# A change to a kernel

A Trainium2 kernel in raw Bass. Each change is traced through the code before it is run; then its result is given, and at the end why.

## The inputs

From the reference program:

~~~python
D_MODEL = 1024
BATCH = 1
SEQ = 512
DEPTH = 2
GRID_W = 64
CTX_LEN = 256
N_MIXERS = 3
N_MOD = 9
EPS = 1e-6
ROPE_BASE = 10000.0
D_FF = 128 * ((8 * D_MODEL + 3 * 128 - 1) // (3 * 128))
MLA_HEADS = D_MODEL // 128
MLA_NOPE = 128
MLA_ROPE = 64
MLA_V = 128
MLA_Q_RANK = 3 * D_MODEL // 8
MLA_KV_RANK = D_MODEL // 4
Q_BLOCK = 128
RET_HEADS = D_MODEL // 256
RET_DK = 256
RET_DV = 512
RET_CHUNK = 128
S5_GROUP = 16
S5_GROUPS = D_MODEL // S5_GROUP
S5_STATE = 64
S5_CHUNK = 128
DT_MIN = 1e-3
DT_MAX = 1e-1
N_MLA = (DEPTH + N_MIXERS - 1) // N_MIXERS
N_RET = (DEPTH + N_MIXERS - 2) // N_MIXERS
N_S5 = (DEPTH + N_MIXERS - 3) // N_MIXERS
kernel_name = 'hybrid_mla_retention_s5_dit'
~~~

The reference program's inputs, by name, type and shape:

~~~text
x: float32 [1, 512, 1024]
c: float32 [1, 1024]
ctx: float32 [1, 256, 1024]
c_ctx: float32 [1024]
ada_w: float32 [2, 1024, 9216]
ada_b: float32 [2, 9216]
norm_g: float32 [2, 3, 1024]
ffn_w_in: float32 [2, 2, 1024, 5632]
ffn_w_out: float32 [2, 2, 2816, 1024]
mla_w_in: float32 [1, 1024, 704]
mla_q_norm: float32 [1, 384]
mla_kv_norm: float32 [1, 256]
mla_w_uq: float32 [1, 384, 1536]
mla_w_ukv: float32 [1, 256, 2048]
mla_q_gain: float32 [1, 192]
mla_k_gain: float32 [1, 192]
mla_w_o: float32 [1, 1024, 1024]
ret_w_in: float32 [1, 1024, 6144]
ret_log1m_gamma: float32 [1, 2, 4]
ret_gn_gain: float32 [1, 2048]
ret_w_o: float32 [1, 2048, 1024]
s5_lam_re: float32 [0, 2, 64, 64]
s5_lam_im: float32 [0, 2, 64, 64]
s5_log_dt: float32 [0, 2, 64]
s5_b_re: float32 [0, 2, 64, 64, 16]
s5_b_im: float32 [0, 2, 64, 64, 16]
s5_c_re: float32 [0, 2, 64, 16, 64]
s5_c_im: float32 [0, 2, 64, 16, 64]
s5_d: float32 [0, 1024]
s5_glu_w: float32 [0, 1024, 2048]
s5_glu_b: float32 [0, 2048]
~~~

## The kernel

This version passes the check below. Parts that the changes do not touch are left out, as marked.

~~~python
from contextlib import ExitStack, contextmanager
import numpy as np
import concourse.bass as bass
from concourse import mybir
F32 = mybir.dt.float32
F32R = mybir.dt.float32r
ACT = mybir.ActivationFunctionType
ALU = mybir.AluOpType
AX_X = mybir.AxisListType.X
P = 128
D = 1024
KD = D // P
S, L = 512, 256
T = S + L
# ... lines 15 to 17 left out
N_MOD = 9
EPS = 1e-6
HEADS, NOPE, ROPE, DV = 8, 128, 64, 128
Q_RANK, KV_RANK = 384, 256
PAIRS = HEADS // 2
# ... lines 23 to 35 left out
HALVES = ((0, L), (L, L))
# ... lines 37 to 39 left out
TILES = [(0, q) for q in (4, 0, 1, 2, 3)] + [(1, q) for q in (0, 1, 2, 3, 4)]
C_BANKS = (2, 5, 6, 7, 1, 4, 0, 3)
C_ORDER = (4, 6, 0, 7, 5, 1, 2, 3)
E_BANKS = ((1, 0), (0, 0), (4, 0), (3, 0), (2, 0), (5, 0), (2, L), (5, L))
Q_HI = 3 * 384
FIRST_CTX = ((2, 0, 5, L), (6, 0, 7, L))
# ... lines 46 to 48 left out
_at = 0
for _name, _n in (("c", KD * 2), ("ada_b", 2 * N_MOD * KD), ("norm_g", 6 * KD * 2), ("q_norm", 3), ("kv_norm", 2),
                  ("qg_nope", 1), ("qg_rope", 1), ("kg_nope", 1), ("kg_rope", 1), ("gn", 16), ("log1m", 8)):
# ... lines 52 to 58 stand in the diff
        self.n, self.i, self.per = {}, None, {}
    def ahead(self, sem, n):
        k = self.n.get(sem.name, 0) + n
# ... lines 62 to 64 left out
    def next(self, sem, n=1):
        v = self.ahead(sem, n)
        self.n[sem.name] = self.n.get(sem.name, 0) + n
        return v
    @contextmanager
    def loop(self, eng, times, per):
        before = dict(self.n)
        self.per = {s.name: v for s, v in per.items()}
        with eng.Fori(0, times) as i:
            self.i = i
            yield i
        took = {k: v - before.get(k, 0) for k, v in self.n.items() if v != before.get(k, 0)}
        assert took == self.per, f"an iteration takes {took}"
        for k, v in took.items():
            self.n[k] = before.get(k, 0) + v * times
        self.i, self.per = None, {}
def build(nc, weights, ada0, ada, c_rows, vecs, consts, x_in, rope_mla, rope_ret, dist_in, out):
    with ExitStack() as ctx:
        def sb(name, shape, dt=F32, where=ctx):
            return where.enter_context(nc.sbuf_tensor(name, shape, dt))
        def sem(name):
            return ctx.enter_context(nc.semaphore(name))
        ps = ctx.enter_context(nc.psum_tensor("ps", [P, 8, 512], F32))
# ... lines 88 to 92 left out
        xn_plain = sb("xn_plain", [P, 2, KD * T])
        raw = sb("raw", [P, 2, UNIT])
        wh = sb("wh", [P, 2, UNIT], F32R)
        wl_mem = ExitStack()
        wl = sb("wl", [P, 2, UNIT], F32R, wl_mem)
        wl_mem.close()
# ... lines 99 to 107 stand in the diff
        coef = sb("coef", [P, 2, KD, 2])
        lg = sb("lg", [P, 7, 8])
        row = sb("row", [P, 3, 2, 2])
        eps = sb("eps", [P, 1])
        table = sb("table", [P, 1])
        def v(name):
            a, b = _cols[name]
            return vec[:, a:b]
# ... lines 116 to 139 left out
        pre_sq = sb("pre_sq", [P, 4, T], F32, pre_mem)
        pre_kv = sb("pre_kv", [P, 4, T], F32, pre_mem)
        pre_mem.close()
        qn = sb("qn", [P, 2, 2, T], F32R, mla_mem)
        kn = sb("kn", [P, 2, 2, T], F32R, mla_mem)
        cs = sb("cs", [P, 2, S], F32, mla_mem)
        sqb = sb("sqb", [P, T], F32, mla_mem)
        nrm = sb("nrm", [P, 3, T], F32, mla_mem)
# ... lines 148 to 159 left out
        far = sb("far", [P, DIST_W - L], F32, ret_mem)
        ret_mem.close()
        dec_flat = dec[:].rearrange("p a t -> p (a t)")
        dec_lat, dec_ctx = dec_flat[:, 0:DIST_W], dec_flat[:, DIST_W:DIST_W + 640]
        xf = [t[:].rearrange("p k t -> p (k t)") for t in (xnh, xnl)]
# ... lines 165 to 173 stand in the diff
        loaded, x_loaded = sem("loaded"), sem("x_loaded")
        raw_full = [sem(f"raw_full{s}") for s in range(2)]
        w_hi = [sem(f"w_hi{s}") for s in range(2)]
        w_ready = [sem(f"w_ready{s}") for s in range(2)]
# ... lines 178 to 186 left out
        dve_step = sem("dve_step")
# ... lines 188 to 192 left out
        y_full, y_added = sem("y_full"), sem("y_added")
        lat_full = sem("lat_full")
        item_full, item_sq, item_ms, item_std = sem("item_full"), sem("item_sq"), sem("item_ms"), sem("item_std")
# ... lines 196 to 201 stand in the diff
        wo_used, heads_full = sem("wo_used"), sem("heads_full")
        q_part, early_hi = sem("q_part"), sem("early_hi")
        o_full, o_hi, o_ready = sem("o_full"), sem("o_hi"), sem("o_ready")
# ... lines 205 to 212 left out
        def two_tiles(bank):
            return ps[:, bank, :].rearrange("p (t e) -> p t e", t=2)
# ... lines 215 to 219 left out
        def _(sp):
            c = Count()
            sp.dma_start(vec[:], vecs).then_inc(loaded, 16)
            sp.dma_start(mats[:], consts[:, 0:N_MATS]).then_inc(loaded, 16)
# ... lines 224 to 230 left out
            with c.loop(sp, (N_UNITS - 2) // 2, {w_ready[0]: 1, w_ready[1]: 1}) as i:
                for s in range(2):
                    sp.wait_ge(w_ready[s], c.next(w_ready[s]))
                    sp.dma_start(raw[:, s, :], weights[bass.ds(i * 2 + (2 + s), 1)].rearrange("u p e -> (u p) e")
                                 ).then_inc(raw_full[s], 16)
            if N_UNITS % 2:
                sp.wait_ge(w_ready[0], c.next(w_ready[0]))
# ... lines 238 to 244 left out
        def _(pool):
# ... lines 246 to 265 left out
            pool.wait_ge(item_full, 5)
            pool.dma_start(wl_plain[:, 1, UNIT - 4 * P:UNIT], consts[:, N_MATS:N_MATS + 4 * P]).then_inc(heads_full, 16)
# ... lines 268 to 274 left out
        def _(pe):
            c = Count()
            mm = nc.tensor.matmul
# ... lines 278 to 281 left out
            def w(s, a, n=P):
                return wh[:, s, a:a + n], wl[:, s, a:a + n]
            def xn(k, a, n):
                return xnh[:, k, a:a + n], xnl[:, k, a:a + n]
            def quarter_sums(bank, at, sq, n_tok, first=True, last=True, mat=ones):
                n = n_tok // 4
                for g in range(4):
                    ins = mm(ps[32 * g:32 * g + 32, bank, at:at + n], mat, sq[:, g * n:g * n + n],
                             start=first, stop=last)
                return ins
            def spread(banks, inv, n_tok, heads=False):
                n = n_tok // 4
                for g in range(4):
                    mat = quarter[:, 2 * g:2 * g + 1].to_broadcast([P, P]) if not heads else by_head[:, g, :]
# ... lines 296 to 329 left out
            def ffn(n_streams, slot, parts=STREAMS, start=False, in_quarters=False):
# ... lines 331 to 359 left out
                def start_ups():
# ... lines 361 to 368 left out
                    def ada_turn(g):
# ... lines 370 to 372 left out
                        for u in range(2):
                            for j in range(2):
                                at = 4 * u + 2 * j
# ... lines 376 to 473 left out
            def project(n_item, lhs, rhs, ks):
                for i, (t0, n) in enumerate(STREAMS):
                    for k in range(ks):
                        ins = three(ps[:, sets[n_item % 3][i], 0:n], lhs(k), rhs(k, t0, n), k == 0, k == ks - 1)
                ins.then_inc(item_full, 1)
            def item_sum(bank, at, sq, first=True, last=True, mat=ones):
                pe.wait_ge(item_sq, c.next(item_sq))
                quarter_sums(bank, at, sq, T, first, last, mat).then_inc(item_ms, 1)
            def item_spread(buf=0, heads=False):
                pe.wait_ge(item_inv, c.next(item_inv))
                spread((6, 7), inv[buf], T, heads).then_inc(item_rms, 1)
# ... lines 485 to 518 left out
            pre(4, s0, 1, 1).then_inc(item_full, 1)
# ... lines 520 to 522 left out
            pe.wait_ge(item_v, c.next(item_v, 3))
            pre(5, s0, 3, 1, range(0, 4))
            item_spread()
            pre(5, s0, 3, 1, range(4, KD)).then_inc(item_full, 1)
            pe.wait_ge(item_ready, c.next(item_ready, 3))
            slot = s1
            def scores(n, hh, q):
                if n >= 2:
                    pe.wait_ge(exp_done, c.next(exp_done))
                b = 2 * (n % 2)
                for i, (t0, n_key) in enumerate(STREAMS if q < 4 else (STREAMS[1],) * 2):
                    bank = ps[:, b + i, 0:n_key]
                    qs = slice(q * P, q * P + P) if q < 4 else slice(S + i * P, S + i * P + P)
                    ks = slice(t0, t0 + n_key)
                    three(bank, (qn[:, 0, hh, qs], qn[:, 1, hh, qs]), (kn[:, 0, hh, ks], kn[:, 1, hh, ks]), True, False)
                    mm(bank, qrr[:, hh, qs], krr[:, 1, ks], start=False, stop=False)
                    ins = mm(bank, qrr[:, hh, qs], krr[:, 0, ks], start=False, stop=True)
                ins.then_inc(s_full, 1)
            def turn(n, hh, q):
                pe.wait_ge(p_done, c.next(p_done))
                if n >= 1:
                    pe.wait_ge(pt_ready, c.next(pt_ready))
                d = 2 * (n % 2)
                if q < 4:
                    for kc in range(6):
                        if kc == 4 and n >= 1:
                            pe.wait_ge(pt_ready, c.next(pt_ready))
# ... lines 550 to 553 left out
                else:
# ... lines 555 to 559 left out
                    if n >= 1:
                        pe.wait_ge(pt_ready, c.next(pt_ready))
            def weigh(hh, part, keys=range(6)):
                bank, at = (6 + hh, L * part) if part < 2 else (7 - hh, 0)
                q0 = L * part
                if part == 2:
                    keys = (4, 5)
                for kc in keys:
                    probs = (ptc[0][:, kc - 4, :], ptc[1][:, kc - 4, :]) if part == 2 else \
                        (pt[0][:, kc, q0:q0 + L], pt[1][:, kc, q0:q0 + L])
                    ins = three(ps[:, bank, at:at + L], (vv[0][:, kc, hh * DV:hh * DV + DV], vv[1][:, kc, hh * DV:hh * DV + DV]),
# ... lines 571 to 574 left out
            def pair(first=False, last=False):
                cq = lambda k, t0, n: (cqn[:, 0, k, t0:t0 + n], cqn[:, 1, k, t0:t0 + n])
                ckv = lambda k, t0, n: (ckvn[:, 0, k, t0:t0 + n], ckvn[:, 1, k, t0:t0 + n])
                def added(n=2):
                    if not first:
# ... lines 580 to 622 stand in the diff
                        for k in range(2):
# ... lines 624 to 640 stand in the diff
                        pe.wait_ge(y_added, c.next(y_added))
                    ins = three(ps[:, O_BANKS[m % 4], :], w((s0, s1)[kk], m * P),
                                (oo[0][:, kk, 0:S], oo[1][:, kk, 0:S]), kk == 0, kk == 1)
                    if kk == 1:
# ... lines 645 to 651 stand in the diff
                        pe.wait_ge(v_ready, c.next(v_ready, 2))
                        pe.wait_ge(item_v, c.next(item_v))
                    turn(n, hh, q)
# ... lines 655 to 660 left out
                    if n == 7:
                        pe.wait_ge(o_ready, c.next(o_ready))
                        weigh(1, 0)
                    if n == 8:
                        pe.wait_ge(w_ready[s0], c.next(w_ready[s0]))
                        pe.wait_ge(o_ready, c.next(o_ready))
                        pe.wait_ge(exp_done, c.next(exp_done))
# ... lines 668 to 670 left out
                pe.wait_ge(pt_ready, c.next(pt_ready, 2))
                weigh(1, 2)
                pe.wait_ge(exp_done, c.next(exp_done))
                project_out(1, 0)
                project_out(3, 0)
                pe.wait_ge(w_ready[s1], c.next(w_ready[s1]))
                pe.wait_ge(o_ready, c.next(o_ready))
                for m, kk in tuple((m, 1) for m in range(4)) + tuple((m, kk) for m in range(4, KD) for kk in range(2)):
                    project_out(m, kk)
                pe.wait_ge(o_ready, c.next(o_ready))
                def project_ctx(m, kk, bank, col):
# ... lines 682 to 685 left out
                    if kk == 1:
                        ins.then_inc(y_full, 1)
# ... lines 688 to 704 left out
                    project_ctx(m, 1, *E_BANKS[m])
                norm_spread(0)
                for m in (2, 3, 6, 7):
# ... lines 708 to 715 stand in the diff
            slot = ffn(2, slot, in_quarters=True)
            slot = ffn(2, slot)
            s0, s1 = slot, 1 - slot
            def values(s, bank, t):
                for tc in (2 * t, 2 * t + 1):
                    at = 256 * (tc % 2)
                    for k in range(KD):
                        ins = three(ps[:, bank, at:at + 256], xn(k, tc * P, P), w(s, k * 256, 256), k == 0, k == KD - 1)
                ins.then_inc(v_full, 1)
# ... lines 725 to 730 left out
            def head(first=False, last=False):
                pe.wait_ge(w_ready[s0], c.next(w_ready[s0]))
# ... lines 733 to 740 left out
                pe.wait_ge(w_ready[s1], c.next(w_ready[s1]))
# ... lines 742 to 758 left out
                pe.wait_ge(w_ready[s0], c.next(w_ready[s0]))
# ... lines 760 to 766 left out
                pe.wait_ge(v_ready, c.next(v_ready))
                values(s0, 6, 2)
                pe.wait_ge(qk_ready, c.next(qk_ready, 2 if first else 3))
                if first:
                    pe.wait_ge(v_ready, c.next(v_ready))
# ... lines 772 to 778 left out
                pe.wait_ge(w_ready[s1], c.next(w_ready[s1]))
# ... lines 780 to 840 left out
        def _(act):
# ... lines 842 to 857 left out
            def sqrt_table():
                fn(table[:], eps[:], ACT.Sqrt)
# ... lines 860 to 865 left out
            def norm_hi(i, m, layer, k, parts=STREAMS):
                t0, n = parts[i]
                act.wait_ge(prod_done, c.next(prod_done))
                fn(xnh[:, m, t0:t0 + n], act_buf[:, m % 2, t0:t0 + n], ACT.Identity,
                   bias=mod_col(layer, 3 * k)[:, m, (t0 == S):(t0 == S) + 1]).then_inc(xn_hi, 1)
# ... lines 871 to 953 left out
            act.wait_ge(dve_step, c.next(dve_step))
            fn(c_col[:, :, 0:2], v("c").rearrange("p (k j) -> p k j", j=2), ACT.Silu).then_inc(c_set, 1)
            fn(lg[:, 0, :], v("log1m"), ACT.Exp).then_inc(lg_step, 1)
# ... lines 957 to 959 left out
            def ada_copy(g):
# ... lines 961 to 963 left out
                fn(ada_rows[:].rearrange("p u e -> p (u e)"), ps[:, 2, :], ACT.Copy).then_inc(ada0_row, 1)
# ... lines 965 to 969 left out
            def first_part(q):
# ... lines 971 to 973 left out
                fn(wh[:, 0, a:a + UNIT // 4], raw[:, 0, a:a + UNIT // 4], ACT.Copy).then_inc(w0_hi, 1)
# ... lines 975 to 995 left out
            def both(n_item):
                b = 2 * (n_item % 3)
# ... lines 998 to 1011 stand in the diff
                   ).then_inc(item_std, 1)
            def hi(dst, src, wait=item_v):
                act.wait_ge(wait, c.next(wait))
                fn(dst, src, ACT.Copy).then_inc(item_hi, 1)
            def pre_part(dst, sq, bank, part, gain=None):
                t0, n = STREAMS[part]
                if gain is None:
                    fn(dst[:, t0:t0 + n], ps[:, bank, 0:n], ACT.Copy)
                else:
                    fn(dst[:, t0:t0 + n], ps[:, bank, 0:n], ACT.Identity, scale=gain)
                return fn(sq[:, t0:t0 + n], ps[:, bank, 0:n], ACT.Square)
            dsts = [nrm[:, k, :] for k in range(3)] + [pre_kv[:, k, :] for k in (0, 1, 3)]
            sqs = [pre_sq[:, k, :] for k in (0, 1, 2, 3, 0, 1)]
            act.wait_ge(lat_full, c.next(lat_full))
            pre_part(dsts[0], sqs[0], 0, 0)
            act.wait_ge(item_full, c.next(item_full))
            split_hi(s0)
            pre_part(dsts[1], sqs[1], 1, 0)
            for item in range(2):
                pre_part(dsts[item], sqs[item], 4 + item, 1).then_inc(item_sq, 1)
            for item in (2, 3):
                act.wait_ge(item_full, c.next(item_full))
                pre_part(dsts[item], sqs[item], item, 0)
                pre_part(dsts[item], sqs[item], 4 + item, 1).then_inc(item_sq, 1)
            split_hi(s1, 3 * 384)
            root(Q_RANK, 4, 0, 3)
            for k in range(3):
                hi(cqn[:, 0, k, :], nrm[:, k, :])
            act.wait_ge(item_full, c.next(item_full))
            pre_part(dsts[4], sqs[4], 0, 0)
            pre_part(dsts[4], sqs[4], 1, 1).then_inc(item_sq, 1)
            root(KV_RANK, 5, 0, 2)
            act.wait_ge(item_full, c.next(item_full))
            pre_part(dsts[5], sqs[5], 2, 0, v("kg_rope"))
            pre_part(dsts[5], sqs[5], 3, 1, v("kg_rope")).then_inc(item_sq, 1)
            split_hi(s0, 1024)
            for k in range(2):
                hi(ckvn[:, 0, k, :], pre_kv[:, k, :])
            root(2 * ROPE, 4, 0, buf=1)
            slot = s1
# ... lines 1052 to 1064 stand in the diff
                    act.wait_ge(pt_full, c.next(pt_full))
                    fn(pt[0][:, 0:4, q * P:q * P + P], ps[:, 4, :].rearrange("p (k q) -> p k q", k=4), ACT.Copy).then_inc(pt_hi, 1)
                    act.wait_ge(pt_full, c.next(pt_full))
                    fn(pt[0][:, 4:6, q * P:q * P + P], ps[:, 5, 0:256].rearrange("p (k q) -> p k q", k=2), ACT.Copy).then_inc(pt_hi, 1)
                else:
                    act.wait_ge(pt_full, c.next(pt_full, 2))
                    fn(ptc[0], ps[:, 4, :].rearrange("p (k q) -> p k q", k=2), ACT.Copy).then_inc(pt_hi, 2)
            def attended(hh, context):
                act.wait_ge(o_full, c.next(o_full))
                t0, n = STREAMS[context]
                bank = 7 if hh != context else 6
# ... lines 1076 to 1104 stand in the diff
                for n, (hh, q) in enumerate(TILES):
                    turned(n, hh, q)
# ... lines 1107 to 1113 stand in the diff
                    if n == 6:
                        attended(0, 0)
                attended(1, 0)
# ... lines 1117 to 1119 left out
                    return
                act.wait_ge(wo_used, c.next(wo_used))
                split_hi(s0, Q_HI)
# ... lines 1123 to 1129 stand in the diff
            pair(last=True)
            slot = ffn(2, slot, (1, 0), load_c=True)
            def part(wait, done, dst, src):
                act.wait_ge(wait, c.next(wait))
                fn(dst, src, ACT.Copy).then_inc(done, 1)
# ... lines 1135 to 1141 left out
            def at(n):
                return slice(n, n + 1) if isinstance(n, int) else bass.ds(n, 1)
            def head(i, last=False):
                lgf, nlgb = lg[:, 1, at(i)], lg[:, 2, at(i + RET_HEADS)]
                def ctx_keys():
                    act.wait_ge(qk_full, c.next(qk_full))
                    fn(rk[:, 0, 0, S:T], ps[:, 4, 0:L], ACT.Copy)
                    fn(rk[:, 0, 1, S:T], ps[:, 5, 0:L], ACT.Copy).then_inc(qk_hi, 1)
                def rows(kind):
                    for j in range(2):
                        part(qk_val, qk_hi, kind(j), rt[:, j, :])
                def value(t):
                    bank = 0 if first and t == 1 else 6 + t % 2
                    part(v_full, v_hi, rv[:, 0, 2 * t:2 * t + 2, :], two_tiles(bank))
# ... lines 1156 to 1167 left out
                fn(far[:], dist[:, L:DIST_W], ACT.Exp, bias=lg[:, 6, at(i + RET_HEADS)], scale=nlgb).then_inc(dec_exp, 1)
# ... lines 1169 to 1189 left out
                for j in range(4):
# ... lines 1191 to 1194 left out
                    fn(rt[:, (j - 1) % 2, :] if j else rrs[:], dec[:, j, :], ACT.Square).then_inc(vsq_done, 1)
# ... lines 1196 to 1226 left out
        def _(dve):
            c = Count()
            tt, ts, stt = nc.vector.tensor_tensor, nc.vector.tensor_scalar, nc.vector.scalar_tensor_tensor
# ... lines 1230 to 1232 left out
            def step(ins):
                ins.then_inc(dve_step, 1)
                dve.wait_ge(dve_step, c.next(dve_step))
            def ada_unit(s, half):
                dve.wait_ge(ada_full[s], c.next(ada_full[s], 16))
                for t in range(2):
                    w = adaw[:, s, t * D:t * D + D]
                    for j, prod in enumerate((ada_prod[:, t, :], w)):
                        ins = nc.vector.tensor_tensor_reduce(
                            out=prod, in0=w, in1=c_act[:, j, :], scale=1.0, scalar=0.0, op0=ALU.mult, op1=ALU.add,
                            accum_out=ada_sum[:, 2 * half + t, j:j + 1])
                ins.then_inc(ada_used, 1)
                dve.wait_ge(ada_used, c.next(ada_used))
            def ada_out(half, unit, n):
                b0 = _cols["ada_b"][0]
                at = slice(2 * unit, 2 * unit + n) if isinstance(unit, int) else bass.ds(2 * unit, n)
                bias = vec[:, b0:b0 + 2 * N_MOD * KD].rearrange("p (k j) -> p k j", j=1)[:, at, :]
# ... lines 1250 to 1256 left out
            def ada_quarter(s, q):
# ... lines 1258 to 1261 left out
                ins = nc.vector.tensor_tensor_reduce(
                    out=(ada_prod[:, t, :], w)[j], in0=w, in1=c_act[:, j, :], scale=1.0, scalar=0.0, op0=ALU.mult, op1=ALU.add,
                    accum_out=ada_sum[:, 4 + t, j:j + 1])
# ... lines 1265 to 1365 left out
            def ffn(n_streams, slot, after=None, ada_first=None, ada_early=False, last=False, between=None):
# ... lines 1367 to 1393 left out
                at = ada_first
# ... lines 1395 to 1457 left out
            def ada_first(g):
# ... lines 1459 to 1461 left out
                bias = vec[:, b0:b0 + 2 * KD].rearrange("p (w k j) -> p w k j", w=2, j=1)[:, :, 2 * g:2 * g + 2, :]
# ... lines 1463 to 1480 left out
            for g in range(KD // 2):
# ... lines 1482 to 1484 left out
                for m in (2 * g, 2 * g + 1):
                    stt(out=act_buf[:, m % 2, 0:S], in0=h[:, m, 0:S], scalar=coef[:, 0, m, 0:1], in1=ps[:, 6, :],
                        op0=ALU.mult, op1=ALU.mult).then_inc(prod_done, 1)
                for m in (2 * g, 2 * g + 1):
                    dve.wait_ge(xn_hi, c.next(xn_hi))
                    stt(out=xnl[:, m, 0:S], in0=act_buf[:, m % 2, 0:S], scalar=shift[:, m, 0:1],
                        in1=xnh[:, m, 0:S].bitcast(F32), op0=ALU.add, op1=ALU.subtract).then_inc(xn_ready, 1)
# ... lines 1492 to 1502 left out
            gate_cols = {n: v(n) for n in ("q_norm", "kv_norm", "qg_nope", "qg_rope", "kg_nope", "kg_rope")}
            def inverse(buf=0):
                dve.wait_ge(item_std, c.next(item_std))
                nc.vector.reciprocal(inv[buf], inv[buf]).then_inc(item_inv, 1)
            spread_row = ps[:, 6:8, :].rearrange("p b t -> p (b t)")[:, 0:T]
            def scaled(row, gain, spread=True):
                if spread:
                    dve.wait_ge(item_rms, c.next(item_rms))
                if gain is None:
                    dve.wait_ge(item_rot, c.next(item_rot))
                    ins = tt(row, row, spread_row, ALU.mult)
                else:
                    ins = stt(out=row, in0=row, scalar=gain, in1=spread_row, op0=ALU.mult, op1=ALU.mult)
                ins.then_inc(item_v, 1)
            def lo(dst, hi_part, src):
                dve.wait_ge(item_hi, c.next(item_hi))
                tt(dst, src, hi_part.bitcast(F32), ALU.subtract).then_inc(item_ready, 1)
            def rotated(rope, bank):
                dve.wait_ge(item_swapped, c.next(item_swapped))
                tt(rope[:, 0:S], rope[:, 0:S], cs[:, 0, :], ALU.mult)
                step(tt(ps[:, bank, :], ps[:, bank, :], cs[:, 1, :], ALU.mult))
                tt(rope[:, 0:S], rope[:, 0:S], ps[:, bank, :], ALU.add).then_inc(item_rot, 1)
# ... lines 1525 to 1533 left out
            inverse()
            g = gate_cols["kv_norm"]
            for k in range(3):
                if k < 2:
                    scaled(pre_kv[:, k, :], g[:, k:k + 1], k == 0)
                if k == 1:
                    split_lo(s0, 1024)
                if k:
                    lo(ckvn[:, 1, k - 1, :], ckvn[:, 0, k - 1, :], pre_kv[:, k - 1, :])
            inverse(1)
            slot = s1
            def maximum(n, hh, q):
                dve.wait_ge(s_full, c.next(s_full))
                b = n % 2
                if q < 4:
# ... lines 1549 to 1555 stand in the diff
                step(nc.vector.reciprocal(row[:, 2, b, 0:parts], row[:, 1, b, 0:parts]))
                for i in range(parts):
                    at = (2 * b + i) * P
                    ins = ts(nrm[:, 2, at:at + P], ident, row[:, 2, b, i:i + 1], None, ALU.mult)
                ins.then_inc(p_done, 1)
            def turned(n, hh, q):
                if q < 4:
                    for k0, k1 in ((0, 4), (4, 6)):
                        dve.wait_ge(pt_hi, c.next(pt_hi))
                        tt(pt[1][:, k0:k1, q * P:q * P + P], ps[:, 4 + k0 // 4, 0:(k1 - k0) * P].rearrange(
                            "p (k q) -> p k q", q=P), pt[0][:, k0:k1, q * P:q * P + P].bitcast(F32), ALU.subtract
                           ).then_inc(pt_ready, 1)
                else:
                    dve.wait_ge(pt_hi, c.next(pt_hi, 2))
                    tt(ptc[1], ps[:, 4, :].rearrange("p (k q) -> p k q", k=2), ptc[0].bitcast(F32), ALU.subtract).then_inc(pt_ready, 2)
            def attended(hh, context):
                dve.wait_ge(o_hi, c.next(o_hi))
                t0, n = STREAMS[context]
                bank = 7 if hh != context else 6
                tt(oo[1][:, hh, t0:t0 + n], ps[:, bank, 0:n], oo[0][:, hh, t0:t0 + n].bitcast(F32),
# ... lines 1576 to 1617 stand in the diff
                    if n + 1 < len(TILES):
# ... lines 1619 to 1625 stand in the diff
                        attended(0, 1)
                    if n == 6:
# ... lines 1628 to 1633 left out
                for m in range(KD):
                    add_part(m, STREAMS[0], O_BANKS[m % 4])
                for n, m in enumerate(C_ORDER):
# ... lines 1637 to 1650 stand in the diff
            def rotate(b):
                cos, sin = cr[:, 0, :], cr[:, 1, :]
                tt(rt[:, 0, :], ps[:, b, :], cos, ALU.mult)
                step(tt(rt[:, 2, :], ps[:, b + 1, :], sin, ALU.mult))
                tt(rt[:, 0, :], rt[:, 0, :], rt[:, 2, :], ALU.subtract).then_inc(qk_val, 1)
                step(tt(rt[:, 1, :], ps[:, b + 1, :], cos, ALU.mult))
                step(tt(rt[:, 2, :], ps[:, b, :], sin, ALU.mult))
                tt(rt[:, 1, :], rt[:, 1, :], rt[:, 2, :], ALU.add).then_inc(qk_val, 1)
            def query(s):
# ... lines 1660 to 1662 left out
                for j in range(2):
                    dve.wait_ge(qk_hi, c.next(qk_hi))
                    ins = tt(rq[:, 1, j, :], rt[:, j, :], rq[:, 0, j, :].bitcast(F32), ALU.subtract)
# ... lines 1666 to 1673 left out
            def at(n):
                return slice(n, n + 1) if isinstance(n, int) else bass.ds(n, 1)
            def head(i, last=False):
# ... lines 1677 to 1691 left out
                def value(t, bank):
                    dve.wait_ge(v_hi, c.next(v_hi))
                    tt(rv[:, 1, 2 * t:2 * t + 2, :], two_tiles(bank), rv[:, 0, 2 * t:2 * t + 2, :].bitcast(F32),
                       ALU.subtract).then_inc(v_ready, 1)
# ... lines 1696 to 1702 left out
                stt(out=dec_lat, in0=dist[:], scalar=lgf, in1=dec_lat, op0=ALU.mult, op1=ALU.min).then_inc(dec_done, 1)
# ... lines 1704 to 1755 left out
                for j in range(5):
                    if j < 4:
# ... lines 1758 to 1760 left out
                        tt(dec[:, j, :], dec[:, j, :], rt[:, 1 + j % 2, :], ALU.mult).then_inc(g_val, 1)
# ... lines 1762 to 1801 left out
def _mla_units(w_in, w_uq, w_ukv, w_o):
# ... lines 1803 to 1806 left out
    for p in range(PAIRS):
        a, b = 2 * p, 2 * p + 1
        q = np.concatenate([uq[:, a, :NOPE], uq[:, b, :NOPE], uq[:, a, NOPE:], uq[:, b, NOPE:]], 1)
        kv = np.concatenate([ukv[:, a, :NOPE], ukv[:, b, :NOPE], ukv[:, a, NOPE:], ukv[:, b, NOPE:]], 1)
# ... lines 1811 to 1821 left out
    return order
def _angles(pos, dim):
    inv = (np.float32(10000.0) ** (-np.arange(0, dim, 2, dtype=np.float32) / np.float32(dim))).astype(np.float32)
# ... lines 1825 to 1839 stand in the diff
    a_row, a_col = _angles(pos // 64, 32), _angles(pos % 64, 32)
    ang = np.concatenate([a_row, a_row, a_col, a_col], 1).T
    sign = np.where((np.arange(64) & 16) == 0, -1.0, 1.0).astype(np.float32)[:, None]
# ... lines 1843 to 1847 left out
    return mats, rope, ret, dist
def kernel(**inputs):
# ... lines 1850 to 1876 left out
    mats, rope, ret, dist = _tables()
# ... lines 1878 to 1886 left out
~~~

## The check

Each version is built for the chip and then run in the instruction-level simulator with its race detector on. The run must end, and the outputs must be finite and agree with the reference within bounds. A version can fail by a data race, a semaphore race, a deadlock, NaN or inf, wrong values, a read of memory that it has not written, or a refusal by the build. The simulator fills memory that was never written with NaN and refuses most reads of bytes that still belong to an earlier tile.

## Change 1, to the kernel above

~~~diff
--- before.py
+++ after.py
@@ -52,7 +52,7 @@
     _cols[_name] = (_at, _at + _n)
     _at += _n
 N_VEC = _at
-N_MATS = 2 * P + 74
+N_MATS = 2 * P + 108
 DIST_W = 896
 class Count:
     def __init__(self):
@@ -99,9 +99,11 @@
         wl_plain = sb("wl_plain", [P, 2, UNIT])
         mats = sb("mats", [P, N_MATS])
         swap, ident = mats[:, 0:P], mats[:, P:2 * P]
-        ones, ones64 = mats[:, 2 * P:2 * P + 32], mats[:, 2 * P + 32:2 * P + 64]
-        pick = mats[:, 2 * P + 64:2 * P + 66]
-        quarter = mats[:, 2 * P + 66:N_MATS]
+        ones, ones64 = mats[:, 2 * P:2 * P + 32], mats[:, 2 * P + 64:2 * P + 96]
+        of_head = mats[:, 2 * P + 16:2 * P + 48], mats[:, 2 * P + 32:2 * P + 64]
+        pick = mats[:, 2 * P + 96:2 * P + 98]
+        quarter = mats[:, 2 * P + 98:2 * P + 106]
+        next_quarter = mats[:, 2 * P + 100:2 * P + 108]
         by_head = wl_plain[:, 1, UNIT - 4 * P:UNIT].rearrange("p (g m) -> p g m", g=4)
         vec = sb("vec", [P, N_VEC])
         mods = sb("mods", [P, 2 * N_MOD * KD, 2])
@@ -165,9 +167,12 @@
         pt = [t[:, 0:3072].rearrange("p (k q) -> p k q", k=6) for t in xf]
         vv = [t[:, 3072:4608].rearrange("p (k e) -> p k e", k=6) for t in xf]
         ptc = [t[:, 0, UNIT - 512:UNIT].rearrange("p (k q) -> p k q", k=2) for t in (wh, wl)]
-        item_rows = [xn_plain[:, i, a:a + T] for i, a in ((0, 0), (0, T), (0, 2 * T), (1, 5376), (0, 5376))]
+        item_rows = [xn_plain[:, i, a:a + T] for i, a in ((0, 0), (0, 2 * T), (0, 5376))]
         item_sqs = [xn_plain[:, 1, a:a + T] for a in (0, T)]
         inv = (irms[:], nrm[:, 2, 512:512 + T // 4])
+        q_std = nrm[:, 0, 0:T // 4]
+        q_inv = nrm[:, 2, 704:728]
+        Q_AT = (0, 8, 18, 4, 12, 22)
         def p_row(n):
             return (nrm[:, 0, :], sqb[:], nrm[:, 1, :])[n % 3]
         oo = [t[:, 4608:6144].rearrange("p (j t) -> p j t", j=2) for t in xf]
@@ -196,6 +201,7 @@
         item_inv, item_rms = sem("item_inv"), sem("item_rms")
         item_v, item_swapped, item_rot = sem("item_v"), sem("item_swapped"), sem("item_rot")
         item_hi, item_ready = sem("item_hi"), sem("item_ready")
+        q_std_done, q_turned = sem("q_std_done"), sem("q_turned")
         v_full, v_hi, v_ready = sem("v_full"), sem("v_hi"), sem("v_ready")
         s_full, max_done, exp_done, p_done = sem("s_full"), sem("max_done"), sem("exp_done"), sem("p_done")
         pt_full, pt_hi, pt_ready = sem("pt_full"), sem("pt_hi"), sem("pt_ready")
@@ -580,43 +586,19 @@
                         pe.wait_ge(y_added, c.next(y_added, n))
                 def turned_half(rope, bank):
                     mm(ps[:, bank, :], swap, rope[:, 0:S], start=True, stop=True).then_inc(item_swapped, 1)
-                if first:
-                    pe.wait_ge(w_ready[s0], c.next(w_ready[s0]))
-                else:
-                    pe.wait_ge(q_part, c.next(q_part))
-                added()
-                project(0, lambda k: w(s0, k * 384 + 256), cq, 3)
-                if first:
-                    item_sum(4, 0, pre_sq[:, 1, :])
-                    turned_half(pre_kv[:, 3, :], 5)
-                else:
-                    pe.wait_ge(w_ready[s0], c.next(w_ready[s0]))
-                added()
-                project(1, lambda k: w(s0, k * 384), cq, 3)
-                item_sum(1, L, item_sqs[0], mat=ones64)
-                turned_half(item_rows[0], 0)
-                if first:
-                    pe.wait_ge(item_v, c.next(item_v, 2))
-                    item_spread(1)
-                    pe.wait_ge(item_rot, c.next(item_rot))
-                added()
-                pe.wait_ge(w_ready[s1], c.next(w_ready[s1]))
-                project(2, lambda k: w(s1, k * 512), ckv, 2)
-                item_sum(3, L, item_sqs[1])
-                if first:
-                    pe.wait_ge(item_v, c.next(item_v))
-                    pe.wait_ge(heads_full, 16)
-                added()
-                item_spread(0, heads=True)
-                pe.wait_ge(item_rot, c.next(item_rot))
-                project(3, lambda k: w(s0, k * 384 + 128), cq, 3)
-                item_sum(5, L, item_sqs[0])
-                pe.wait_ge(item_v, c.next(item_v))
-                item_spread(1)
-                project(4, lambda k: w(s1, k * 512 + P), ckv, 2)
-                item_sum(1, L, item_sqs[1])
-                pe.wait_ge(item_v, c.next(item_v))
-                item_spread(0)
+                def head_sums(hh):
+                    pe.wait_ge(item_sq, c.next(item_sq))
+                    ins = quarter_sums(7, L, item_sqs[hh], T, hh == 0, hh == 1, of_head[hh])
+                    if hh:
+                        ins.then_inc(item_ms, 1)
+                def turned_std():
+                    pe.wait_ge(q_std_done, c.next(q_std_done))
+                    for rows, at, cols, mat in ((slice(0, P), 0, slice(0, P), quarter),
+                                                (slice(0, 64), 8, slice(P, P + 64), quarter),
+                                                (slice(64, P), 8, slice(0, 64), next_quarter),
+                                                (slice(0, P), 16, slice(64, 64 + P), quarter)):
+                        ins = mm(ps[rows, 7, 448 + at:456 + at], q_std[:, cols], mat, start=True, stop=True)
+                    ins.then_inc(q_turned, 1)
                 def value(t):
                     for tc in (2 * t, 2 * t + 1):
                         at = 256 * (tc % 2)
@@ -624,17 +606,52 @@
                             ins = three(ps[:, 4 + t % 2, at:at + 256], ckv(k, tc * P, P), w(s1, k * 512 + 256, 256),
                                         k == 0, k == 1)
                     ins.then_inc(v_full, 1)
+                if first:
+                    pe.wait_ge(w_ready[s0], c.next(w_ready[s0]))
+                else:
+                    pe.wait_ge(q_part, c.next(q_part))
+                added()
+                project(0, lambda k: w(s0, k * 384), cq, 3)
+                if first:
+                    item_sum(4, 0, pre_sq[:, 1, :])
+                    turned_half(pre_kv[:, 3, :], 5)
+                else:
+                    pe.wait_ge(w_ready[s0], c.next(w_ready[s0]))
+                added()
+                project(1, lambda k: w(s0, k * 384 + 128), cq, 3)
+                if first:
+                    pe.wait_ge(item_v, c.next(item_v, 2))
+                    item_spread(1)
+                    pe.wait_ge(item_rot, c.next(item_rot))
+                    pe.wait_ge(item_v, c.next(item_v))
+                added(4)
+                head_sums(0)
+                project(2, lambda k: w(s0, k * 384 + 256), cq, 3)
+                head_sums(1)
+                pe.wait_ge(w_ready[s1], c.next(w_ready[s1]))
+                pe.wait_ge(item_ready, c.next(item_ready))
+                project(3, lambda k: w(s1, k * 512), ckv, 2)
+                item_sum(5, L, item_sqs[0], mat=ones64)
+                turned_half(item_rows[0], 4)
+                pe.wait_ge(item_ready, c.next(item_ready))
+                project(4, lambda k: w(s1, k * 512 + P), ckv, 2)
+                turned_std()
+                item_sum(1, L, item_sqs[1])
+                pe.wait_ge(item_rot, c.next(item_rot))
                 value(0)
+                if first:
+                    pe.wait_ge(heads_full, 16)
+                item_spread(0, heads=True)
                 item_sum(3, L, item_sqs[0])
+                value(1)
                 pe.wait_ge(item_v, c.next(item_v))
                 item_spread(1)
-                value(1)
                 pe.wait_ge(v_ready, c.next(v_ready))
                 value(2)
-                pe.wait_ge(item_ready, c.next(item_ready, 4 if first else 3))
-                scores(0, *TILES[0])
                 pe.wait_ge(item_v, c.next(item_v))
                 item_spread(0)
+                pe.wait_ge(item_ready, c.next(item_ready, 3 if first else 2))
+                scores(0, *TILES[0])
                 scores(1, *TILES[1])
                 def project_out(m, kk):
                     if kk == 0 and m >= 4:
@@ -645,7 +662,7 @@
                         ins.then_inc(y_full, 1)
                 for n, (hh, q) in enumerate(TILES):
                     if n == 3:
-                        pe.wait_ge(item_ready, c.next(item_ready, 2))
+                        pe.wait_ge(item_ready, c.next(item_ready))
                     if n + 2 < len(TILES):
                         scores(n + 2, *TILES[n + 2])
                     if n == 0:
@@ -708,8 +725,8 @@
                     project_ctx(m, 1, *E_BANKS[m])
                 c.next(y_added, KD)
             pair(first=True)
-            with c.loop(pe, PAIRS - 2, {w_ready[0]: 2, w_ready[1]: 2, q_part: 1, item_v: 5, item_sq: 5, item_inv: 5,
-                                        item_ready: 5, item_rot: 1, v_ready: 3, exp_done: 10, p_done: 10, pt_ready: 20, o_ready: 4,
+            with c.loop(pe, PAIRS - 2, {w_ready[0]: 2, w_ready[1]: 2, q_part: 1, item_v: 3, item_sq: 5, item_inv: 3,
+                                        item_ready: 5, item_rot: 1, q_std_done: 1, v_ready: 3, exp_done: 10, p_done: 10, pt_ready: 20, o_ready: 4,
                                         y_added: 16}):
                 pair()
             pair(last=True)
@@ -998,14 +1015,17 @@
                 return ps[:, b:b + 2, :].rearrange("p b t -> p (b t)")[:, 0:T]
             def take(n_item, between=None):
                 act.wait_ge(item_full, c.next(item_full))
-                fn(item_sqs[n_item % 2], both(n_item), ACT.Square)
+                ins = fn(item_sqs[n_item % 2], both(n_item), ACT.Square)
+                if n_item < 2:
+                    ins.then_inc(item_sq, 1)
                 if between is not None:
                     root(*between)
-                if n_item:
-                    ins = fn(item_rows[n_item], both(n_item), ACT.Copy)
+                if n_item < 2:
+                    fn(qn[:, 0, n_item, :], both(n_item), ACT.Identity, scale=v("qg_nope")).then_inc(item_hi, 1)
+                elif n_item == 2:
+                    fn(item_rows[0], both(n_item), ACT.Identity, scale=v("qg_rope")).then_inc(item_sq, 1)
                 else:
-                    ins = fn(item_rows[n_item], both(n_item), ACT.Identity, scale=v("qg_rope"))
-                ins.then_inc(item_sq, 1)
+                    fn(item_rows[n_item - 2], both(n_item), ACT.Copy).then_inc(item_sq, 1)
             def root(dim, bank, at=L, n_ms=1, buf=0):
                 act.wait_ge(item_ms, c.next(item_ms, n_ms))
                 fn(inv[buf], ps[:, bank, at:at + T // 4], ACT.Sqrt, bias=eps[:, 0:1], scale=1.0 / dim
@@ -1052,13 +1072,12 @@
             def exponent(n, hh, q):
                 act.wait_ge(max_done, c.next(max_done))
                 b = n % 2
-                if q < 4:
-                    flat = ps[:, 2 * b:2 * b + 2, :].rearrange("p b t -> p (b t)")
-                    ins = fn(p_row(n), flat[:, 0:T], ACT.Exp, bias=row[:, 0, b, 0:1], accum_out=row[:, 1, b, 0:1])
-                else:
-                    for i in range(2):
-                        ins = fn(p_row(n)[:, L * i:L * i + L], ps[:, 2 * b + i, 0:L], ACT.Exp, bias=row[:, 0, b, i:i + 1],
-                                 accum_out=row[:, 1, b, i:i + 1])
+                for i in range(1 if q < 4 else 2):
+                    at = Q_AT[q + i] + hh
+                    src = ps[:, 2 * b:2 * b + 2, :].rearrange("p b t -> p (b t)")[:, 0:T] if q < 4 else ps[:, 2 * b + i, 0:L]
+                    n_key = T if q < 4 else L
+                    ins = fn(p_row(n)[:, L * i:L * i + n_key], src, ACT.Exp, bias=row[:, 0, b, i:i + 1], scale=q_inv[:, at:at + 1],
+                             accum_out=row[:, 1, b, i:i + 1])
                 ins.then_inc(exp_done, 1)
             def turned(n, hh, q):
                 if q < 4:
@@ -1076,29 +1095,30 @@
                 fn(oo[0][:, hh, t0:t0 + n], ps[:, bank, 0:n], ACT.Copy).then_inc(o_hi, 1)
             s0, s1 = slot, 1 - slot
             def pair(first=False, last=False):
+                if not first:
+                    sqrt_table()
                 take(0)
                 take(1)
-                root(ROPE, 1)
-                take(2, (NOPE, 3, L, 1, 1))
                 if first:
                     hi(krr[:, 0, :], pre_kv[:, 3, :])
+                take(2)
+                act.wait_ge(item_ms, c.next(item_ms))
+                fn(q_std, ps[:, 7, L:L + T // 4], ACT.Sqrt, bias=eps[:, 0:1], scale=1.0 / NOPE).then_inc(q_std_done, 1)
+                take(3, (ROPE, 5))
+                take(4, (NOPE, 1, L, 1, 1))
+                def value(t):
+                    act.wait_ge(v_full, c.next(v_full))
+                    fn(vv[0][:, 2 * t:2 * t + 2, :], two_tiles(4 + t % 2), ACT.Copy).then_inc(v_hi, 1)
+                value(0)
+                root(NOPE, 3)
                 act.wait_ge(item_v, c.next(item_v))
                 for hh in range(2):
                     own = slice(ROPE * hh, ROPE * hh + ROPE)
                     ins = fn(qrr[own, hh, :], item_rows[0][own], ACT.Copy)
                 ins.then_inc(item_hi, 1)
-                take(3, (NOPE, 5))
-                hi(qn[:, 0, 0, :], item_rows[1])
-                take(4, (NOPE, 1, L, 1, 1))
-                hi(kn[:, 0, 0, :], item_rows[2])
-                def value(t):
-                    act.wait_ge(v_full, c.next(v_full))
-                    fn(vv[0][:, 2 * t:2 * t + 2, :], two_tiles(4 + t % 2), ACT.Copy).then_inc(v_hi, 1)
-                value(0)
-                root(NOPE, 3)
+                value(1)
                 split_hi(s0, 1024)
-                value(1)
-                hi(qn[:, 0, 1, :], item_rows[3])
+                hi(kn[:, 0, 0, :], item_rows[1])
                 value(2)
                 exponent(0, *TILES[0])
                 exponent(1, *TILES[1])
@@ -1107,7 +1127,7 @@
                     if n + 2 < len(TILES):
                         exponent(n + 2, *TILES[n + 2])
                     if n == 0:
-                        hi(kn[:, 0, 1, :], item_rows[4])
+                        hi(kn[:, 0, 1, :], item_rows[2])
                     if n == 2:
                         attended(0, 1)
                         split_hi(s1, 1024)
@@ -1123,7 +1143,7 @@
                 act.wait_ge(y_full, c.next(y_full, 2 * KD))
                 split_hi(s1, 1024)
             pair(first=True)
-            with c.loop(act, PAIRS - 2, {item_full: 5, item_ms: 5, item_v: 5, v_full: 3, max_done: 10,
+            with c.loop(act, PAIRS - 2, {item_full: 5, item_ms: 4, item_v: 3, v_full: 3, max_done: 10,
                                          pt_full: 20, o_full: 4, wo_used: 1, y_full: 16, raw_full[0]: 32, raw_full[1]: 32}):
                 pair()
             c.next(y_added, 2 * KD * (PAIRS - 1))
@@ -1549,7 +1569,11 @@
                     out_, in_ = row[:, 0, b, 0:1], ps[:, 2 * b:2 * b + 2, :].rearrange("p b t -> p (b t)")[:, 0:T]
                 else:
                     out_, in_ = row[:, 0, b, :], ps[:, 2 * b:2 * b + 2, 0:L]
-                nc.vector.tensor_reduce(out_, in_, AX_X, ALU.max, negate=True).then_inc(max_done, 1)
+                step(nc.vector.tensor_reduce(out_, in_, AX_X, ALU.max, negate=True))
+                for i in range(1 if q < 4 else 2):
+                    at = Q_AT[q + i] + hh
+                    ins = tt(row[:, 0, b, i:i + 1], row[:, 0, b, i:i + 1], q_inv[:, at:at + 1], ALU.mult)
+                ins.then_inc(max_done, 1)
             def diagonal(n, hh, q):
                 dve.wait_ge(exp_done, c.next(exp_done))
                 b, parts = n % 2, 1 if q < 4 else 2
@@ -1576,42 +1600,46 @@
                    ALU.subtract).then_inc(o_ready, 1)
             s0, s1 = slot, 1 - slot
             def pair(first=False, last=False):
+                def query_lo(hh):
+                    dve.wait_ge(item_hi, c.next(item_hi))
+                    flat = ps[:, 2 * hh:2 * hh + 2, :].rearrange("p b t -> p (b t)")[:, 0:T]
+                    stt(out=qn[:, 1, hh, :], in0=flat, scalar=gate_cols["qg_nope"], in1=qn[:, 0, hh, :].bitcast(F32),
+                        op0=ALU.mult, op1=ALU.subtract).then_inc(item_ready, 1)
+                def value(t):
+                    dve.wait_ge(v_hi, c.next(v_hi))
+                    tt(vv[1][:, 2 * t:2 * t + 2, :], two_tiles(4 + t % 2), vv[0][:, 2 * t:2 * t + 2, :].bitcast(F32),
+                       ALU.subtract).then_inc(v_ready, 1)
                 if first:
                     dve.wait_ge(tab_full, 16)
                     rotated(pre_kv[:, 3, :], 5)
-                inverse()
-                rotated(item_rows[0], 0)
-                if first:
                     scaled(pre_kv[:, 3, :], None)
-                scaled(item_rows[0], None)
-                inverse(1)
+                query_lo(0)
+                query_lo(1)
                 if first:
                     lo(krr[:, 1, :], krr[:, 0, :], pre_kv[:, 3, :])
+                rotated(item_rows[0], 4)
+                dve.wait_ge(item_std, c.next(item_std))
+                step(nc.vector.reciprocal(inv[0], inv[0]))
+                tt(inv[0], inv[0], q_std, ALU.mult).then_inc(item_inv, 1)
+                dve.wait_ge(q_turned, c.next(q_turned))
+                step(nc.vector.reciprocal(q_inv, ps[:, 7, 448:472]))
+                inverse(1)
+                value(0)
+                scaled(item_rows[0], None)
+                inverse()
                 dve.wait_ge(item_hi, c.next(item_hi))
                 for hh in range(2):
                     own, other = (slice(ROPE * g, ROPE * g + ROPE) for g in (hh, 1 - hh))
                     ins = tt(qrr[other, hh, :], item_rows[0][own], qrr[own, hh, :].bitcast(F32), ALU.subtract)
                 ins.then_inc(item_ready, 1)
-                scaled(item_rows[1], gate_cols["qg_nope"])
-                inverse()
-                lo(qn[:, 1, 0, :], qn[:, 0, 0, :], item_rows[1])
-                inverse(1)
+                scaled(item_rows[1], gate_cols["kg_nope"])
+                value(1)
+                lo(kn[:, 1, 0, :], kn[:, 0, 0, :], item_rows[1])
+                value(2)
                 scaled(item_rows[2], gate_cols["kg_nope"])
-                def value(t):
-                    dve.wait_ge(v_hi, c.next(v_hi))
-                    tt(vv[1][:, 2 * t:2 * t + 2, :], two_tiles(4 + t % 2), vv[0][:, 2 * t:2 * t + 2, :].bitcast(F32),
-                       ALU.subtract).then_inc(v_ready, 1)
-                lo(kn[:, 1, 0, :], kn[:, 0, 0, :], item_rows[2])
-                value(0)
-                scaled(item_rows[3], gate_cols["qg_nope"])
-                inverse()
-                value(1)
-                lo(qn[:, 1, 1, :], qn[:, 0, 1, :], item_rows[3])
-                value(2)
                 maximum(0, *TILES[0])
-                scaled(item_rows[4], gate_cols["kg_nope"])
+                maximum(1, *TILES[1])
                 diagonal(0, *TILES[0])
-                maximum(1, *TILES[1])
                 for n, (hh, q) in enumerate(TILES):
                     if n + 2 < len(TILES):
                         maximum(n + 2, *TILES[n + 2])
@@ -1619,7 +1647,7 @@
                         diagonal(n + 1, *TILES[n + 1])
                     turned(n, hh, q)
                     if n == 0:
-                        lo(kn[:, 1, 1, :], kn[:, 0, 1, :], item_rows[4])
+                        lo(kn[:, 1, 1, :], kn[:, 0, 1, :], item_rows[2])
                     if n in (1, 3):
                         split_lo((s0, s1)[n // 2], 1024)
                     if n == 2:
@@ -1637,14 +1665,14 @@
                     add_part(m, STREAMS[1], C_BANKS[m])
                     if n == 1:
                         dve.wait_ge(w_hi[s0], c.next(w_hi[s0]))
-                        for a, b, done in ((256, 384, q_part), (0, 256, w_ready[s0])):
+                        for a, b, done in ((0, 128, q_part), (128, 384, w_ready[s0])):
                             of = [t[:, s0, 0:Q_HI].rearrange("p (k e) -> p k e", k=3)[:, :, a:b] for t in (wl, raw, wh)]
                             tt(of[0], of[1], of[2].bitcast(F32), ALU.subtract).then_inc(done, 1)
                 split_lo(s1, 1024)
             pair(first=True)
-            with c.loop(dve, PAIRS - 2, {item_std: 5, item_hi: 5, item_swapped: 1, v_hi: 3, s_full: 10, exp_done: 10,
-                                         pt_hi: 20, o_hi: 4, y_full: 16, item_rot: 1, w_hi[0]: 2, w_hi[1]: 2, item_rms: 5,
-                                         dve_step: 1 + 10}):
+            with c.loop(dve, PAIRS - 2, {item_std: 3, item_hi: 5, item_swapped: 1, v_hi: 3, s_full: 10, exp_done: 10,
+                                         pt_hi: 20, o_hi: 4, y_full: 16, item_rot: 1, w_hi[0]: 2, w_hi[1]: 2, item_rms: 3,
+                                         q_turned: 1, dve_step: 3 + 20}):
                 pair()
             pair(last=True)
             slot = ffn(2, slot, (1, 0), ADA_1, True)
@@ -1825,15 +1853,17 @@
     return pos.astype(np.float32)[:, None] * inv[None, :]
 def _tables():
     mats = np.zeros((P, N_MATS + 4 * P), np.float32)
-    mats[:, 2 * P:2 * P + 32] = 1.0
-    mats[:64, 2 * P + 32:2 * P + 48] = mats[64:, 2 * P + 48:2 * P + 64] = 1.0
+    mats[:, 2 * P:2 * P + 32] = mats[:, 2 * P + 48:2 * P + 64] = 1.0
+    mats[:64, 2 * P + 64:2 * P + 80] = mats[64:, 2 * P + 80:2 * P + 96] = 1.0
     for p in range(P):
         mats[p ^ 16, p] = 1.0
         mats[p, P + p] = 1.0
         if p % 32 < 2:
-            mats[p, 2 * P + 64 + p % 32] = 1.0
+            mats[p, 2 * P + 96 + p % 32] = 1.0
         if p % 16 == 0:
-            mats[p, 2 * P + 66 + p // 16] = 1.0
+            mats[p, 2 * P + 98 + p // 16] = 1.0
+            if p < 32:
+                mats[p, 2 * P + 106 + p // 16] = 1.0
             at = N_MATS + P * (p // 32) + 64 * (p % 32 // 16)
             mats[p, at:at + 64] = 1.0
     pos = np.arange(S)
~~~

### Trace

1. Hunks in order.
   - `N_MATS` grows by 34 columns.
   - `mats` is re-sliced; `of_head` and `next_quarter` are new.
   - `item_rows` shrinks to three. `q_std` (nrm row 0), `q_inv` (nrm row 2, 704:728) and `Q_AT` are new.
   - Semaphores `q_std_done` and `q_turned` are new.
   - PE pair: items are reordered to q0, q1, q rope, k0, k1; `head_sums` and `turned_std` use bank 7; the `item_ready` waits are redistributed.
   - PE loop counts change.
   - ACT: `take` writes qn directly, `exponent` gains a scale, the pair order and loop counts change.
   - DVE: `maximum` multiplies by `q_inv`, `query_lo` reads PSUM, the pair is reordered, the q split columns and loop counts change.
   - `_tables` follows the new columns.

2. Tables. `of_head[0]` is columns 16:48, sixteen ones then sixteen zeros. `of_head[1]` is 32:64, zeros then ones. `ones64` at 64:96 matches its writes. `quarter` at 98:106 selects p = 16j. `next_quarter` at 100:108 selects p//16 = j+2, and columns 106 and 107 wrap to p = 0 and 16. All are written.

3. Does `Q_AT` address the right tokens? Quarter g holds tokens 192g to 192g+191.
   - q=0: column 0, tokens 0 to 127.
   - q=1: column 8, tokens 128 to 191 on rows 0:64; `next_quarter` supplies 192 to 255 on rows 64:128.
   - q=2: column 16+2=18, tokens 256 to 383.
   - q=3: column 4, tokens 384 to 511.
   - q=4: column 12, tokens 512 to 639.
   - q=5: column 22, tokens 640 to 767.

   The largest index is 23 of 24. The values are right, and every column is a positive root before the reciprocal.

4. Algebra. qn now lacks its inverse norm. The rope part is multiplied by inv_rope times `q_std`, so the exponent's scale `q_inv` restores both. The negated maximum is multiplied by the same positive factor, behind a `step`. This closes.

5. Bank 7. `head_sums` writes 256:448 and `turned_std` 448:472; the spread uses bank 7 only to column 256. Between `head_sums(0)` (start) and `head_sums(1)` PE writes banks 4 and 5 only, so the written bits survive; the Trainium skill's PSUM page says a first matmul clears the whole bank in its quadrants. `turned_std` clears them after the ACT read, behind `q_std_done`.

6. `added`. `C_ORDER` maps to banks 1,0,2,3,4,5,6,7. The waits 2, 2, 4 release banks 0/1, then 2/3, then 4 to 7, which matches projects 0, 1, 2 and bank 7. The total remains 8.

7. Loop counts per middle pair.
   - PE: `item_v` 1+1+1=3, `item_sq` 2+3=5, `item_inv` 3, `item_ready` 1+1+2+1=5.
   - ACT: `item_ms` 1+3=4, `item_v` 3.
   - DVE: `item_std` 3, `item_hi` 2+1+2=5, `dve_step` 1+2+20.

   The asserts hold.

8. Scratch. Diagonals use nrm row 2 to column 512, `inv[1]` 512:704, `q_inv` from 704: disjoint. `q_std` shares nrm row 0 with `p_row(0)`, but `exponent(0)` waits on `max_done`, which DVE issues after its `q_std` read and after `q_turned`, hence after the PE reads.

9. The direct DVE reads of projected items in PSUM are new. `project(3)` has `sets[3 % 3]`, and ACT's `both` gives banks 0 and 1, which `query_lo(0)` reads directly on DVE. `project(4)` takes banks 2 and 3, read by `query_lo(1)`. The ACT reads are covered: Square 1 follows the Identity of item 0 and is met in `head_sums(1)`; `item_sum(5, ...)` covers the Identity of item 1. The DVE reads rest only on the two `item_ready` waits.

10. Do those waits carry the right number? Increments come only from `lo`, `query_lo` and the qrr subtraction. Before the pair: three cqn parts, then `lo(ckvn[:, 1, k - 1, :], ...)` for k = 1 and 2, total 5. PE's printed count before the pair is `pe.wait_ge(item_ready, c.next(item_ready, 3))`, for cqn. From `def pair` to `project(3)` every PE line is printed, and none takes the two ckvn increments. So `project(3)` waits for 4 and `project(4)` for 5. The increments wanted are 6 (`query_lo(0)`) and 7 (`query_lo(1)`). Lines before the pair are partly left out, and a count there could change this; the printed 3 is exactly the cqn count.

11. Could the old order live with a lag of two? Old `project(2)` needed ckvn and stood behind `item_rot`, which DVE issues after both ckvn splits. Old `scores(0)` stood behind a `v_ready`, issued after `lo(kn[:, 1, 0, :], ...)`. Old item rows were ACT copies, so no DVE read of the nope banks needed `item_ready`. Old `scores(5)` at n=3 followed the `p_done` of tile 2, whose diagonal follows the kn1 split. Every use was covered elsewhere, so the passing version does not contradict the lag.

12. Does something else cover the new uses? Before `project(3)` PE has `item_rot` and the `item_v` of pre_kv, both ahead of `query_lo(0)` on DVE; `item_sq` is ACT's; `w_ready[s1]` comes from an earlier weight split. None follows `query_lo(0)`. Before `project(4)`, `item_sum(5, ...)` again needs only ACT. The DVE read and the PE write of banks 0 and 1 have no order. The PSUM page states that a TensorE write against a VectorE read in one bank and quadrant is a collision.

13. `scores(0)` in the first pair waits for 8 (through krr) while the kn0 split is increment 10. The new `item_v` wait shows only its scaling; `value(1)` and then the split come later on DVE, and the `v_ready` waited on is `value(0)`'s. A second unordered access, SBUF `kn[:, 1, 0, :]`. Middle pairs keep the same lag, as both sides add 5.

14. Weighing. Tables, token mapping, loop asserts and `added` close. On the printed lines the new reliance on `item_ready` is two short, so the first conflict expected is PE's `project(3)` in banks 0/1 against `query_lo(0)`, in the first pair. The reservation is a left-out count before the pair. Forecast: a data race.

Verdict before the run: it fails with a data race (chance of passing: 37 in 100).

### Result

The version failed with a data race.

~~~text
PsumBankConflict: PSUM bank conflict (core 0): PE WRITE(ps) and the earlier DVE READ(ps) both use PSUM bank 0, partitions 0-31, and nothing orders them: the earlier instruction is DVE instruction #623 and engine PE is only synchronized with DVE instructions through #622.
Prior Instruction I-11212 : DVE TensorScalarPtr wait:S[item_hi]>=6 out=[dt.float32r@qn_set+1536:[[3072, 128], [1, 768]]] in=[dt.float32@ps_set:[[4096, 128], [1, 768]], dt.float32@vec_set+261:[[289, 128], [1, 1]], dt.float32@qn_set:[[3072, 128], [1, 768]]] op0=AluOpType.mult reverse0=False op1=AluOpType.subtract reverse1=False apply_transpose=False is_tensor_scalar_addr=False is_scalar_tensor_tensor=True is_tensor_tensor_scan=False negate_second_output=False  update:S[item_ready]++1
Current Instruction I-1744 :  PE Matmult wait:S[item_ready]>=4 out=[dt.float32@ps_set:[[4096, 128], [1, 512]]] in=[dt.float32r@ckvn_set:[[3072, 128], [1, 512]], dt.float32r@wl_set+2048:[[4096, 128], [1, 128]]] start_tensor_calc=True stop_tensor_calc=False tile_size=(128, 128) tile_position=(0, 0) 
~~~

## Trying a fix

Step 10 found this fault: the PE `Matmult` is `project(3)` waiting for `item_ready` 4, while DVE #623 is `query_lo(0)`, increment 6. Two `ckvn` counts are missing, and step 13's lag goes with them. The same kind of gap is in bank 7: `item_inv` precedes the `q_inv` read there, although it releases `item_spread`.

~~~diff
--- before.py
+++ after.py
@@ -630,5 +630,5 @@
                 head_sums(1)
                 pe.wait_ge(w_ready[s1], c.next(w_ready[s1]))
-                pe.wait_ge(item_ready, c.next(item_ready))
+                pe.wait_ge(item_ready, c.next(item_ready, 3 if first else 1))
                 project(3, lambda k: w(s1, k * 512), ckv, 2)
                 item_sum(5, L, item_sqs[0], mat=ones64)
@@ -1621,7 +1621,7 @@
                 dve.wait_ge(item_std, c.next(item_std))
                 step(nc.vector.reciprocal(inv[0], inv[0]))
-                tt(inv[0], inv[0], q_std, ALU.mult).then_inc(item_inv, 1)
                 dve.wait_ge(q_turned, c.next(q_turned))
                 step(nc.vector.reciprocal(q_inv, ps[:, 7, 448:472]))
+                tt(inv[0], inv[0], q_std, ALU.mult).then_inc(item_inv, 1)
                 inverse(1)
                 value(0)
~~~

PE now waits for 6, 7, 10 and 11 in the first pair, which are both query splits, then `kn` 0 and `kn` 1. Middle pairs still take 5. `item_inv` now follows the bank 7 read, and `turned_std` needs no `item_inv`, so no cycle appears; `dve_step` stays at 23. The remaining risk is a further bank or scratch conflict on left-out lines, which weighs moderately. Chance of passing: 82 in 100.

The patched version passed the check.

The run confirms both hunks together, without a data race or deadlock; neither ran alone, and the patched version was not run on a chip. The count 6 cures the reported conflict in bank 0, and 7 orders the same kind of overwrite in banks 2 and 3. Raising `item_inv` after the `q_inv` reciprocal puts that read before PE's `item_spread(0, heads=True)`, which must not run beside it in bank 7. A separate semaphore, waited for before that spread, would give the same order.

## Why change 1 failed

The rule, from the code's own counts: an `item_ready` wait orders PE behind a DVE step only if its value is at least the count that the step's own increment reaches. In the kernel before the change only ACT read the projected item from those banks, and its `item_sq` ordered the overwrite. Between a pair's `project(0, ...)` and the old `project(3, ...)`, DVE touched bank 0 only in `rotated(item_rows[0], 0)`, and PE waited for `item_rot` before the old `project(3, ...)`.

The bank 7 gap, which no run reported, has its own rule: an increment does not cover what its engine does after it. In the failing version the `item_inv` that releases the spread came before `nc.vector.reciprocal(q_inv, ps[:, 7, 448:472])`. The spread stays below column 256, but disjoint columns of one bank and quadrant still conflict.

The chip would be exposed too. The Trainium skill's PSUM page says a TensorE write against a VectorE read in one bank and quadrant raises `PSUM_COLLISION` and mostly spoils the read. Also, the matmul may replace q values before the low part is formed.

The trace in hindsight. Step 10 decided it, and its count holds. The three cqn increments sat in left-out DVE lines, and other PE lines before the pair are also left out; the message's wait value settles PE's count at 3. Step 12 named the pair that the message reports.

Step 13's second fault also recounts: the kn0 split is increment 10, after cqn 3, ckvn 2, the two queries, krr and qrr. No run of the failing version shows it. In the patched version the first pair's wait reaches 3+3+1+3 = 10, so it is gone.

Step 5 kept bank 7's columns apart, which keeps each write off the other's bytes but does not order PE's heads spread against the DVE read of `q_inv`. No run showed that conflict, because `project(3)` stopped the failing version earlier; the patched version orders the two.

To carry over. When a change makes an existing counted semaphore guard a new access, be it a read of a reused PSUM bank or of an SBUF buffer, add up every increment since the start against the waiter's count; loop totals that match per iteration do not reveal a constant lag left by an earlier phase.
